# A change to a kernel

A Trainium2 kernel in raw Bass. Each change is traced through the code before it is run; then its result is given, and at the end why.

## The inputs

From the reference program:

~~~python
D_MODEL = 1024
BATCH = 1
SEQ = 1024
DEPTH = 1
HEAD_DIM = 64
NSA_HEADS = 4
NSA_KV_HEADS = 1
NSA_GROUP = NSA_HEADS // NSA_KV_HEADS
CMP_BLOCK = 32
CMP_STRIDE = 16
SEL_BLOCK = 32
SEL_TOPK = 4
WINDOW = 512
FORCE_SCORE = 1.0e4
S5_WIDTH = 256
S5_GROUP = 16
S5_GROUPS = S5_WIDTH // S5_GROUP
S5_STATE = 64
SB_HEADS = 4
D_FF = 2048
CONV_WIDTH = 3
Q_BLOCK = 128
NORM_EPS = 1e-6
NEG_INF = -1e30
N_BRANCHES = 3
NSA_Q = NSA_HEADS * HEAD_DIM
NSA_KV = NSA_KV_HEADS * HEAD_DIM
SB_WIDTH = SB_HEADS * HEAD_DIM
OFF_NSA_Q = 0
OFF_CMP = OFF_NSA_Q + NSA_Q
OFF_SEL = OFF_CMP + 2 * NSA_KV
OFF_WIN = OFF_SEL + 2 * NSA_KV
OFF_NSA_G = OFF_WIN + 2 * NSA_KV
OFF_S5 = OFF_NSA_G + NSA_HEADS * 3
OFF_SB = OFF_S5 + S5_WIDTH
OFF_MG = OFF_SB + 3 * SB_WIDTH
IN_COLS = OFF_MG + N_BRANCHES * D_MODEL
kernel_name = 'hybrid_nsa_s5_stickbreak_convffn'
~~~

The reference program's inputs, by name, type and shape:

~~~text
x: float32 [1, 1024, 1024]
norm_mix: float32 [1, 1024]
w_in: float32 [1, 1024, 4748]
nsa_q_gain: float32 [1, 64]
nsa_k_gain: float32 [1, 3, 64]
cmp_pe: float32 [1, 32, 64]
cmp_wk: float32 [1, 1, 32, 64, 64]
cmp_wv: float32 [1, 1, 32, 64, 64]
s5_a_re: float32 [1, 16, 64]
s5_a_im: float32 [1, 16, 64]
s5_log_dt: float32 [1, 16]
s5_b_re: float32 [1, 16, 64, 16]
s5_b_im: float32 [1, 16, 64, 16]
s5_c_re: float32 [1, 16, 16, 64]
s5_c_im: float32 [1, 16, 16, 64]
s5_d: float32 [1, 16, 16]
s5_w_glu: float32 [1, 256, 256]
w_br_nsa: float32 [1, 256, 1024]
w_br_s5: float32 [1, 256, 1024]
w_br_sb: float32 [1, 256, 1024]
w_out: float32 [1, 1024, 1024]
norm_ffn: float32 [1, 1024]
w_up: float32 [1, 1024, 4096]
conv_w: float32 [1, 3, 4096]
conv_b: float32 [1, 4096]
w_down: float32 [1, 2048, 1024]
~~~

## The kernel

This version passes the check below. Parts that the changes do not touch are left out, as marked.

~~~python
from contextlib import ExitStack
import concourse.bass as bass
from concourse import mybir
F32 = mybir.dt.float32
F32R = mybir.dt.float32r
BF16 = mybir.dt.bfloat16
I32 = mybir.dt.int32
ALU = mybir.AluOpType
ACT = mybir.ActivationFunctionType
AX = mybir.AxisListType
P = 128
D = 1024
L = 1024
KC = D // P
TB = L // P
HALF = 512
HD = 64
# ... lines 18 to 21 left out
FF = 2048
# ... lines 23 to 28 left out
GELU = ACT.Gelu_apprx_tanh
# ... lines 30 to 52 left out
NP = len(PANELS)
SLOT = 1280
SWAP = NP % 2
NKV = 268
KV_ORDER = (4, 5, 6, 7, 0, 1, 2, 3)
# ... lines 58 to 61 left out
def program(nc, x, norm_mix, w_in, nsa_q_gain, nsa_k_gain, cmp_pe, cmp_wk, cmp_wv,
            s5_a_re, s5_a_im, s5_log_dt, s5_b_re, s5_b_im, s5_c_re, s5_c_im, s5_d, s5_w_glu,
            w_br_nsa, w_br_s5, w_br_sb, w_out, norm_ffn, w_up, conv_w, conv_b, w_down, out, x2_dram):
    ctx = ExitStack()
    with ctx:
        def sb(name, shape, dt=F32, at=ctx):
            return at.enter_context(nc.sbuf_tensor(name, shape, dt))
        def sem(name):
# ... lines 70 to 75 stand in the diff
        wl = sb("wl", [P, 2, SLOT], F32R)
        zero1 = sb("zero1", [P, 1])
        ident = sb("ident", [P, P])
        ident16 = sb("ident16", [P, P], BF16)
# ... lines 80 to 82 left out
        cmp_mask = sb("cmp_mask", [P, TB, N_CMP], BF16)
        cmp_ok = sb("cmp_ok", [P, N_CMP])
        sel_m = sb("sel_m", [P, TB, N_SEL], BF16)
        sel_a = sb("sel_a", [P, TB, N_SEL], BF16)
        gain1 = sb("gain1", [P, KC])
        gain2 = sb("gain2", [P, KC])
# ... lines 89 to 93 left out
        rowss = sb("rowss", [P, 3, TB])
        gates = sb("gates", [P, TB, 12])
        small = sb("small", [P, 512])
        mix = ExitStack()
        merged = sb("merged", [P, 8, L], at=mix)
        first = ExitStack()
        first_h = sb("first_h", [P, 3, L], F32R, at=first)
        first_l = sb("first_l", [P, 3, L], F32R, at=first)
        first.close()
        arena1 = sb("arena1", [P, 6144], at=mix)
        mixT = sb("mixT", [P, 2, L], at=mix)
        arena2 = sb("arena2", [P, 2048], at=mix)
        arena3 = sb("arena3", [P, 4112], at=mix)
        branch = ExitStack()
        br_h = sb("br_h", [P, 2, L], F32R, at=branch)
        br_l = sb("br_l", [P, 2, L], F32R, at=branch)
        branch.close()
        work0 = sb("work0", [P, 4096], at=mix)
        mix.close()
        ffn = ExitStack()
# ... lines 114 to 124 stand in the diff
        uT = arena2[:, :].rearrange("p (a n) -> p a n", a=2)
        s5w = merged[:, :, :].rearrange("p a n -> p (a n)")
        u_chunk = s5w[:, 0:2048].rearrange("p (g s c) -> p g s c", g=16, s=8)
        y_chunk = s5w[:, 0:2048].rearrange("p (s g c) -> p s g c", s=8, g=16)
# ... lines 129 to 232 left out
        def S(name):
            if name not in sems:
                sems[name] = sem(name)
            return sems[name]
        def n_prod(kind, arg):
# ... lines 238 to 241 left out
            if kind == "kvg":
                return 1 if arg[1] == 0 else TB
# ... lines 244 to 249 left out
        for kind, arg in PANELS:
            n += n_prod(kind, arg)
            prod_after.append(n)
        def prod_before(p):
            return prod_after[p - 1] if p else 0
        landed, per_slot = [], [0, 0]
# ... lines 256 to 261 stand in the diff
            return list(range(max(0, n - 4), n + 1)) if br == "win" else list(range(n + 1))
        ROWS, PIECES = [], []
        for n in range(TB):
            for br in ("win", "sel"):
# ... lines 266 to 271 left out
        ROW_END = {end: row for row, (n, br, h, end) in enumerate(ROWS)}
        PARTNER = {(ROWS[row][:3], kb): i for i, (row, kb, nb, off) in enumerate(PIECES)}
        PV_OPS = [i for i, (row, *rest) in enumerate(PIECES) if ROWS[row][2] % 2]
        PV_EVEN = {i: PARTNER[ROWS[PIECES[i][0]][:2] + (ROWS[PIECES[i][0]][2] - 1,), PIECES[i][1]] for i in PV_OPS}
        PV_COUNT = {}
        for count, i in enumerate(PV_OPS):
# ... lines 278 to 289 left out
        PLAN = fills[0:4] + [("q", n) for n in range(TB)] + fills[4:14] + [("cs", 0), ("cs", 1), ("half", 0)] + fills[14:22]
        PLAN += [("split", 0)] + fills[22:40] + [("pc", 0), ("pc", 1), ("pvc", 0), ("pc", 2), ("pvc", 1), ("pc", 3), ("pvc", 2)]
# ... lines 292 to 297 left out
        for i in range(NPC + LAG_OUT + 1):
# ... lines 299 to 309 left out
                PLAN.append(("o", N_END[i - LAG_OUT]))
            take = round(len(rest) / (NPC - i)) if i < NPC else 0
            PLAN += rest[:take]
# ... lines 313 to 323 stand in the diff
                for t in tiles:
                    eng.dma_start(merged[:, t, :], x[0, t * P:(t + 1) * P, :]).then_inc(S(f"x_in{t}"), 16)
            load_gain = eng.dma_start(gain1[:, :], norm_mix[0].rearrange("(c p) -> p c", p=P),
# ... lines 327 to 329 left out
            def load(dst, src, name="const_in"):
                eng.dma_start(dst, src, allow_slow_non_contiguous=True).then_inc(S(name), 16)
# ... lines 332 to 341 left out
            def load_s5():
# ... lines 343 to 350 left out
                for ri, b in enumerate((s5_b_re, s5_b_im)):
                    load(braw[ri].rearrange("p (i c) -> p i c", c=16), b[0].rearrange("(i g) p c -> (g p) i c", g=2), "s5_in")
                for ri, c in enumerate((s5_c_re, s5_c_im)):
                    load(craw[ri].rearrange("p (m s) -> p m s", m=2), c[0].rearrange("(m a) c s -> (a c) m s", m=2), "s5_in")
            for p, (kind, arg) in enumerate(PANELS):
                if p >= 2:
                    eng.wait_ge(S("w_split"), p - 1)
                dst = raw[:, p % 2, :]
                landing = S(f"w_in{p % 2}")
                if kind == "col":
                    eng.dma_start(dst[:, 0:1024].rearrange("p (k n) -> p k n", k=KC),
                                  w_in[0, :, arg:arg + P].rearrange("(k p) n -> p k n", p=P)).then_inc(landing, 16)
                elif kind == "row":
# ... lines 364 to 372 left out
                elif kind == "merge":
                    b, j = arg
                    c0 = OFF_MG + b * D + j * P
                    eng.dma_start(dst[:, 0:1024].rearrange("p (k n) -> p k n", k=KC),
# ... lines 377 to 385 left out
                if p == 0:
                    load_x(range(4, TB))
# ... lines 388 to 411 left out
                if p == P_OUT + 3:
                    eng.wait_ge(S("mT_lo"), KC)
                    for hf in range(2):
                        eng.dma_start(merged[:, 4 * hf:4 * hf + 4, :],
                                      x[0, hf * HALF:(hf + 1) * HALF, :].rearrange("(t p) d -> p t d", p=P)
                                      ).then_inc(S("x_again"), 16)
# ... lines 418 to 424 stand in the diff
            eng.wait_ge(S("x2_part"), 16)
# ... lines 426 to 458 stand in the diff
            def then(ins):
                seq[0] += 1
                ins.then_inc(S("pool_seq"), 1)
# ... lines 462 to 473 left out
            def split(p, n, s_in, v_in, s_hi, s_lo):
                if s_in:
                    eng.wait_ge(s_in, v_in)
                    eng.tensor_tensor(wh[:, p, 0:n], raw[:, p, 0:n], zero1[:, 0:1].broadcast_to((P, n)),
                                      ALU.add).then_inc(s_hi[0], 1)
                eng.wait_ge(*s_hi)
                eng.tensor_tensor(wl[:, p, 0:n], raw[:, p, 0:n], wh[:, p, 0:n].bitcast(F32),
                                  ALU.subtract).then_inc(s_lo, 1)
            def split_panel(p):
                if p in HIGH_ON_ACT:
                    split(p % 2, n_elem(PANELS[p][0]), None, 0, (S("w_hi"), p + 1), S("w_split"))
# ... lines 485 to 487 left out
                split(p % 2, n_elem(PANELS[p][0]), S(f"w_in{p % 2}"), landed[p], (S("w_hi"), p + 1), S("w_split"))
# ... lines 489 to 497 left out
            select(cmp_mask[:, :, :], [[P, TB], [-16, N_CMP]], ALU.is_ge, NEG, -31, 1)
# ... lines 499 to 501 left out
            select(sel_m[:, :, :], [[P, TB], [-32, N_SEL]], ALU.is_ge, 0.0, -32, 1)
            then(eng.memset(sel_m[:, :, 0:1], 0.0))
            then(eng.memset(sel_a[:, :, :], 0.0))
            select(sel_a[:, :, :], [[P, TB], [-32, N_SEL]], ALU.is_ge, FORCE, -32, 1)
            select(sel_a[:, :, :], [[P, TB], [-32, N_SEL]], ALU.is_ge, -1.0, 0, 1)
            eng.memset(sel_a[:, :, 0:1], FORCE).then_inc(S("consts"), 1)
            split_panel(2)
            eng.wait_ge(S("n1xn"), TB)
# ... lines 510 to 516 left out
            then(eng.iota(kselT[64:65, :], pattern=[[1, L]], base=0, channel_multiplier=0,
                          allow_small_or_imprecise_dtypes=True))
            then(eng.iota(kwinT[64:65, :], pattern=[[1, L]], base=0, channel_multiplier=0,
                          allow_small_or_imprecise_dtypes=True))
            then(eng.memset(kselT[96:P, :], 1.0))
            select(kselT[96:P, :], [[1, L]], ALU.is_ge, 0.0, 0, -32)
            select(kselT[96:P, :], [[-1, L]], ALU.is_ge, 0.0, 31, 32)
# ... lines 524 to 533 left out
                then(eng.memset(qT[64:65, :, h, :], SLOPES[h]))
            eng.memset(zero1[:, :], 0.0).then_inc(S("nsa_consts"), 1)
            eng.wait_ge(S("nsa_consts"), 1)
            for p in range(P_NSAPROJ + 9, NP):
# ... lines 538 to 554 stand in the diff
            def mm3(out_, ah, al, bh, bl, first, last):
                mm(out_, ah, bh, start=first, stop=False, skip_group_check=True)
                mm(out_, ah, bl, start=False, stop=False, skip_group_check=True)
                return mm(out_, al, bh, start=False, stop=last, skip_group_check=True)
            def norm_transposes(tag, hf, groups=range(KC)):
                eng.wait_ge(S("ident_ready"), 1)
                for c in groups:
                    g = hf * KC + c
                    if g >= 8:
                        eng.wait_ge(S(tag + "lo"), g - 3)
                    elif tag == "n2":
                        eng.wait_ge(S("x2_part"), TB + g + 1)
# ... lines 567 to 574 left out
            def col_half(p, hf, bank, part=None, low=None):
                s = p % 2
                for kc in range(KC) if part is None else (2 * part, 2 * part + 1):
                    w = slice(kc * P, (kc + 1) * P)
                    t = slice(hf * HALF, (hf + 1) * HALF)
                    if low is not None:
                        eng.wait_ge(S("n1lo"), low + kc + 1)
                    ins = mm3(ps[:, bank, :], wh[:, s, w], wl[:, s, w], hTh[:, kc, t], hTl[:, kc, t],
                              kc == 0, kc == KC - 1)
                if part in (None, 3):
                    ins.then_inc(S("prod"), 1)
            def row_panels(p, bank_free):
                for i in range(2):
                    panel_ready(p + i)
                    s = (p + i) % 2
                    for b in range(4):
                        if i == 0:
                            bank_free(b)
                        for r in range(2):
                            tb = 2 * b + r
                            for k in range(4):
                                kc = 4 * i + k
# ... lines 597 to 619 left out
            def branch_half(q, hf):
# ... lines 621 to 630 left out
                elif q == 16:
                    eng.wait_ge(S("br_read"), 32)
                    eng.wait_ge(S("on_read"), TB)
# ... lines 634 to 846 left out
            for i in range(2):
                panel_ready(p + 3 + i)
                s = (p + 3 + i) % 2
                for tb in KV_ORDER:
# ... lines 851 to 856 left out
                    for k in range(4):
                        kc = 4 * i + k
# ... lines 859 to 926 left out
            for op in PLAN:
# ... lines 928 to 976 left out
                elif kind == "sc":
                    row, kb, nb, off = PIECES[n]
                    m, br, h = ROWS[row][:3]
                    kT, rows = (kselT, P) if br == "sel" else (kwinT, HD + 1)
# ... lines 981 to 1008 left out
                elif kind == "pv":
# ... lines 1010 to 1012 left out
                    if br == "win" and h == 1 and off == 0:
                        if m >= 2:
                            eng.wait_ge(S("on_read"), m - 1)
                        else:
                            eng.wait_ge(S("cmp_out"), TB)
# ... lines 1018 to 1029 left out
            for g in range(2):
                for i in range(4):
# ... lines 1032 to 1034 left out
                    for tb in (4, 5, 6, 7, 0, 1, 2, 3) if g == 0 and i == 0 else range(TB):
                        if i == 0:
                            if g:
                                eng.wait_ge(S("x2_part"), tb + 1)
                            elif tb < 2:
                                eng.wait_ge(S("th_done"), 47 + tb)
                            elif tb < 4:
                                eng.wait_ge(S("br_read"), 45 + tb)
                            else:
                                eng.wait_ge(S("p_exp"), NPC)
                                eng.wait_ge(S("on_read"), TB)
                        for k in range(2):
                            kc = 2 * i + k
                            eng.wait_ge(S("mT_lo"), kc + 1)
                            t = slice(tb * P, (tb + 1) * P)
                            w = slice(k * HALF, (k + 1) * HALF)
                            ah, al = (first_h[:, kc, t], first_l[:, kc, t]) if kc < 3 else (hTh[:, kc, t], hTl[:, kc, t])
                            ins = mm3(ps[:, tb, :], ah, al, wh[:, s, w], wl[:, s, w], kc == 0, kc == KC - 1)
# ... lines 1053 to 1056 left out
            def up_half(jj, u, k, hf, low=None):
                for kc in range(KC):
                    if low is not None:
                        eng.wait_ge(S("n2lo"), low + kc + 1)
                    w = slice(kc * P, (kc + 1) * P)
                    t = slice(hf * HALF, (hf + 1) * HALF)
                    ins = mm3(ps[:, 4 * u + 2 * k + hf, :], wh[:, k ^ SWAP, w], wl[:, k ^ SWAP, w],
                              hTh[:, kc, t], hTl[:, kc, t], kc == 0, kc == KC - 1)
                if hf:
# ... lines 1066 to 1081 stand in the diff
            up_half(0, 0, 1, 1)
            up_pair(0, 1, True)
# ... lines 1084 to 1109 stand in the diff
            seq = [0]
            def then(ins):
                seq[0] += 1
                ins.then_inc(S("act_seq"), 1)
                eng.wait_ge(S("act_seq"), seq[0])
            def norm_tiles(tag, source_ready, t0, t1):
                for tb in range(t0, t1 + 1):
                    if tb < t1:
# ... lines 1118 to 1122 left out
                    if tb > t0:
# ... lines 1124 to 1126 left out
            def norm_high(tag, gain, hf):
                for g in range(hf * KC, hf * KC + KC):
                    c = g % KC
                    eng.wait_ge(S(tag + "ps"), g + 1)
                    eng.activation(hTh[:, c, hf * HALF:(hf + 1) * HALF], ps[:, n_bank(g), :], ACT.Copy,
# ... lines 1132 to 1136 left out
            norm_tiles("n1", x_ready, 4, TB)
            norm_high("n1", gain1, 1)
            def evac(m):
                t = slice(m % 2 * HALF, (m % 2 + 1) * HALF)
                if m < 4:
                    dst = uT[:, m // 2, t]
                elif m < 12:
# ... lines 1144 to 1147 left out
                eng.activation(dst, ps[:, m % 4, :], ACT.Copy, scale=SCALE if 4 <= m < 8 else 1.0).then_inc(S("main_free"), 1)
            def panel_high(p):
# ... lines 1150 to 1152 left out
                eng.activation(wh[:, p % 2, 0:n], raw[:, p % 2, 0:n], ACT.Copy).then_inc(S("w_hi"), 1)
# ... lines 1154 to 1184 left out
            eng.activation(g_lag, ps[:, 0, 0:256], ACT.Copy).then_inc(S("lag_read"), 1)
            for b in range(4):
                eng.wait_ge(S("wst_ps"), b + 1)
                eng.activation(w_in_st[:, b // 2, b % 2 * 4:b % 2 * 4 + 4, :].rearrange("p i n -> p (i n)"),
                               ps[:, 4 + b, :], ACT.Copy).then_inc(S("wst_read"), 1)
# ... lines 1190 to 1221 left out
            for j in range(NJ + 2):
# ... lines 1223 to 1231 left out
                if j == S5_Y + 2:
                    for m in range(2):
                        eng.wait_ge(S("y_read"), 2 * m + 2)
                        eng.activation(mixT[:, m, :], mixT[:, m, :], GELU).then_inc(S("yg_ready"), 1)
# ... lines 1236 to 1250 left out
            for op in PLAN:
# ... lines 1252 to 1259 left out
                elif kind == "split":
                    eng.wait_ge(S("prod"), prod_after[merge_panel(7)])
                    eng.wait_ge(S("o_read"), 4)
                    for k in range(2):
                        eng.activation(br_h[:, k, :], mixT[:, k, :], ACT.Copy).then_inc(S("mix_hi"), 1)
# ... lines 1265 to 1277 left out
                elif kind == "exp":
# ... lines 1279 to 1282 left out
                    else:
                        eng.wait_ge(S("pvc_done"), TB)
# ... lines 1285 to 1292 left out
                elif kind == "tp":
# ... lines 1294 to 1297 left out
                    src = ps[:, 1, 0:nb * P]
                    if n % 4 >= 2:
                        src = src.rearrange("p (t d) -> p t d", d=HD)
                    eng.activation(pT_slot(n % 4, nb), src, ACT.Copy).then_inc(S("pT_read"), 1)
            def mixed_high(j):
                eng.wait_ge(S("merge_done"), 16 + 2 * j + 2)
                dst = first_h[:, j, :] if j < 3 else hTh[:, j, :]
                eng.activation(dst, merged[:, j, :], ACT.Copy, scale=0.5).then_inc(S("mT_hi"), 1)
# ... lines 1306 to 1311 left out
            for j in range(3, KC):
                mixed_high(j)
            x2_ready = lambda tb: eng.wait_ge(S("x2_part"), TB + tb + 1)
            norm_tiles("n2", x2_ready, 0, 4)
            norm_high("n2", gain2, 0)
            norm_tiles("n2", x2_ready, 4, TB)
            norm_high("n2", gain2, 1)
            def conv_first(j, jj, u, k, peeled):
                eng.wait_ge(S("up_done"), 4 * jj + (2 * u + k + 1))
                if not peeled:
                    eng.wait_ge(S("act_done"), 2 * jj + (u - 1))
                eng.activation(conv[:, u, k, :], ps[:, 4 * u + 2 * k:4 * u + 2 * k + 2, :].rearrange("p a b -> p (a b)"),
                               ACT.Identity, bias=convb[:, bass.ds(j + 16 * k, 1)],
                               scale=convw[:, 2, bass.ds(j + 16 * k, 1)]).then_inc(S("tap2"), 1)
            def ffn_pair(jj, u, peeled):
                j = 2 * jj + u
                conv_first(j, jj, u, 0, peeled)
                conv_first(j, jj, u, 1, peeled)
                eng.wait_ge(S("up_read"), 4 * jj + (2 * u + 1))
                eng.activation(conv[:, u, 0, :], conv[:, u, 0, :], GELU).then_inc(S("gelu_done"), 1)
            eng.wait_ge(S("const_in"), 16 * 9)
            for u in range(2):
                ffn_pair(0, u, True)
# ... lines 1335 to 1354 stand in the diff
            tt, ts, stt = eng.tensor_tensor, eng.tensor_scalar, eng.scalar_tensor_tensor
            def then(ins):
                seq[0] += 1
# ... lines 1358 to 1361 left out
            def norm_tiles(tag, t0, t1, before=lambda tb: None):
                for tb in range(t0, t1 + 1):
                    if tb < t1:
                        before(tb)
                        eng.wait_ge(S(tag + "ss"), tb + 1)
                        ts(rowss[:, 1, tb:tb + 1], rowss[:, 0, tb:tb + 1], 1.0 / D, EPS, ALU.mult, ALU.add
                           ).then_inc(S(tag + "ms"), 1)
                    if tb > t0:
# ... lines 1370 to 1374 left out
            def norm_low(tag, gain, hf):
                for g in range(hf * KC, hf * KC + KC):
                    c = g % KC
                    t = slice(hf * HALF, (hf + 1) * HALF)
                    eng.wait_ge(S(tag + "hi"), g + 1)
                    stt(hTl[:, c, t], ps[:, n_bank(g), :], gain[:, c:c + 1], hTh[:, c, t].bitcast(F32),
                        ALU.mult, ALU.subtract).then_inc(S(tag + "lo"), 1)
            def split_mixT():
                for k in range(2):
                    eng.wait_ge(S("mix_hi"), k + 1)
                    tt(br_l[:, k, :], mixT[:, k, :], br_h[:, k, :].bitcast(F32), ALU.subtract
# ... lines 1386 to 1388 left out
            norm_tiles("n1", 4, TB)
# ... lines 1390 to 1444 left out
            def evac(m, value):
# ... lines 1446 to 1448 left out
                src = ps[:, m % 4, :]
# ... lines 1450 to 1502 left out
            powers(e_pow, p_rev, b_bar, (ALU.subtract, ALU.add)).then_inc(S("e_ready"), 1)
# ... lines 1504 to 1521 left out
            powers(c_pow, p_nat, c_own, (ALU.add, ALU.subtract)).then_inc(S("c_pow"), 1)
# ... lines 1523 to 1578 left out
            def merge(q, halves=(0, 1)):
                p = merge_panel(q)
                th = th_s5 if q < 7 else th_nsa
                for hf in halves:
# ... lines 1583 to 1587 left out
                    stt(dst, th[:, t], 1.0, ps[:, bank, :], ALU.add, ALU.mult).then_inc(S("br_read"), 1)
# ... lines 1589 to 1651 left out
            for i, tb in enumerate(KV_ORDER):
                eng.wait_ge(S("prod"), prod_before(P_NSAPROJ + 4) + i + 1)
                eng.tensor_copy(kv_tok[:, tb, :], ps[:, tb, 0:256])
                if i % 4 == 3:
                    t0 = KV_ORDER[i - 3]
                    eng.tensor_copy(gates[:, t0:t0 + 4, :], ps[:, t0:t0 + 4, 256:NKV]).then_inc(S("kv_read"), 1)
# ... lines 1658 to 1673 left out
            tt(kvv, kvv, over(kgain[:, 1:3, :].unsqueeze(1), (P, TB, 2, HD)), ALU.mult).then_inc(S("k_normed"), 1)
# ... lines 1675 to 1693 left out
            stt(kcn, kcn, small[0:N_CMP, 163:164], kgain[0:N_CMP, 0, :], ALU.mult, ALU.mult).then_inc(S("kcmp_normed"), 1)
# ... lines 1695 to 1767 left out
            for op in PLAN:
# ... lines 1769 to 1795 left out
                elif kind == "o":
                    end = {m: i for i, m in N_END.items()}[n]
                    eng.wait_ge(S("pv_nsa"), PV_COUNT[end])
                    eng.wait_ge(S("cmp_out"), TB)
# ... lines 1800 to 1802 left out
            eng.wait_ge(S("on_read"), TB)
            eng.wait_ge(S("prod"), prod_after[P_SBMERGE + 7])
            for k in range(2):
                then(eng.tensor_copy(br_h[:, k, :], mixT[:, k, :]))
                tt(br_l[:, k, :], mixT[:, k, :], br_h[:, k, :].bitcast(F32), ALU.subtract).then_inc(S("br_ready"), 1)
            def mixed_low(j):
                eng.wait_ge(S("mT_hi"), j + 1)
                high, low = (first_h[:, j, :], first_l[:, j, :]) if j < 3 else (hTh[:, j, :], hTl[:, j, :])
                stt(low, merged[:, j, :], 0.5, high.bitcast(F32), ALU.mult, ALU.subtract).then_inc(S("mT_lo"), 1)
# ... lines 1812 to 1815 left out
            for j in range(3, KC):
# ... lines 1817 to 1822 left out
            for tb in range(TB):
# ... lines 1824 to 1826 left out
            norm_tiles("n2", 0, 4, lambda tb: x2_part(1, tb + 2))
            x2_part(1, 6)
            x2_part(1, 7)
            norm_low("n2", gain2, 0)
            norm_tiles("n2", 4, TB)
            norm_low("n2", gain2, 1)
            def taps(jj, u, k):
                j = 2 * jj + u
                buf = conv[:, u, k, :]
                src = ps[:, 4 * u + 2 * k:4 * u + 2 * k + 2, :].rearrange("p a b -> p (a b)")
                eng.wait_ge(S("tap2"), 4 * jj + (2 * u + k + 1))
                stt(buf[:, 1:L], src[:, 0:L - 1], convw[:, 1, bass.ds(j + 16 * k, 1)], buf[:, 1:L],
                    ALU.mult, ALU.add).then_inc(S("tap1"), 1)
                eng.wait_ge(S("tap1"), 4 * jj + (2 * u + k + 1))
                stt(buf[:, 2:L], src[:, 0:L - 2], convw[:, 0, bass.ds(j + 16 * k, 1)], buf[:, 2:L],
                    ALU.mult, ALU.add).then_inc(S("up_read"), 1)
            def ffn_pair(jj, u):
                for k in range(2):
                    taps(jj, u, k)
                eng.wait_ge(S("up_read"), 4 * jj + (2 * u + 2))
                eng.wait_ge(S("gelu_done"), 2 * jj + (u + 1))
# ... lines 1848 to 1876 stand in the diff
def kernel(**inputs):
    import numpy as _np
    import concourse.bacc as _bacc
# ... lines 1880 to 1883 left out
    for name in _INS:
        a = _np.ascontiguousarray(inputs[name])
        arrays[f"in_{name}"] = a
        args.append(nc.dram_tensor(f"in_{name}", a.shape, _mybir.dt.from_np(a.dtype), kind="ExternalInput").ap())
    out = nc.dram_tensor("out_x", (1, L, D), F32, kind="ExternalOutput").ap()
    x2 = nc.dram_tensor("x2_keep", (L, D), F32, kind="Internal").ap()
# ... lines 1890 to 1892 left out
~~~

## The check

Each version is built for the chip and then run in the instruction-level simulator with its race detector on. The run must end, and the outputs must be finite and agree with the reference within bounds. A version can fail by a data race, a semaphore race, a deadlock, NaN or inf, wrong values, a read of memory that it has not written, or a refusal by the build. The simulator fills memory that was never written with NaN and refuses most reads of bytes that still belong to an earlier tile.

## Change 1, to the kernel above

~~~diff
--- before.py
+++ after.py
@@ -70,6 +70,9 @@
             return ctx.enter_context(nc.semaphore(name))
         ps = ctx.enter_context(nc.psum_tensor("ps", [P, 8, HALF], F32))
         hTh = sb("hTh", [P, KC, L], F32R)
+        plain = ExitStack()
+        low32 = sb("low32", [P, KC, L], at=plain)
+        plain.close()
         hTl = sb("hTl", [P, KC, L], F32R)
         raw = sb("raw", [P, 2, SLOT])
         wh = sb("wh", [P, 2, SLOT], F32R)
@@ -114,11 +117,13 @@
         act = sb("act", [P, 16, L], at=ffn)
         conv = sb("conv", [P, 2, 2, L], at=ffn)
         early = ExitStack()
-        early_h = sb("early_h", [P, 2, L], F32R, at=early)
-        early_l = sb("early_l", [P, 2, L], F32R, at=early)
+        early_h = sb("early_h", [P, 4, HALF], F32R, at=early)
+        early_l = sb("early_l", [P, 4, HALF], F32R, at=early)
         early.close()
         res1 = sb("res1", [P, TB, HALF], at=ffn)
         ffn.close()
+        vflat = res1[:, :, :].rearrange("p a b -> p (a b)")
+        vsum = [vflat[:, 1024 * i:1024 * (i + 1)] for i in range(4)]
         res = [conv[:, :, :, :].rearrange("p a b (c n) -> p (a b c) n", n=HALF), res1[:, :, :]]
         xn = [arena1[:, 1024 * i:1024 * (i + 1)] for i in range(6)]
         w_mix = {0: w_br_nsa, 1: w_br_s5, 2: w_br_sb}
@@ -256,6 +261,7 @@
         for p, (kind, arg) in enumerate(PANELS):
             per_slot[p % 2] += 32 if kind == "merge" else 16
             landed.append(per_slot[p % 2])
+        v_dram = nc.dram_tensor("v_down", (4, FF // 2, HALF), F32, kind="Internal").ap()
         lag_dram = nc.dram_tensor("lag_keep", (16, 16, S5_CHUNK, 16), F32, kind="Internal").ap()
         block = ctx.enter_context(nc.Block())
         def blocks(br, n):
@@ -313,11 +319,34 @@
             rest = rest[take:]
         def n_bank(g):
             return g if g < 8 else 4 + g % 4
-        def dn_consumed(eng, d):
-            if d % 8 == 7:
-                eng.wait_ge(S("y_ready"), 8 * (d // 8 + 1))
+        DN_LEFT = ["a11", "a12", "n2", "s1", "s3", "s4", "a22"]
+        DN_RIGHT = [("w", 0, 0), ("w", 1, 0), ("v", 1), ("v", 0), ("v", 2), ("w", 1, 1), ("v", 3)]
+        DN_SUM = {2: 0, 3: 4, 5: 8}
+        NPAIR, NPIECE = 28, 56
+        whf, wlf = [x[:, :, :].rearrange("p a n -> p (a n)") for x in (wh, wl)]
+        def dn_slot(c):
+            s = (c + 2 * SWAP) % 5
+            return slice(s * HALF, (s + 1) * HALF)
+        def dn_raw(c):
+            return raw[:, (c // 2 % 2) ^ SWAP, c % 2 * HALF:(c % 2 + 1) * HALF]
+        def dn_consumed(eng, c):
+            if c % 8 == 7:
+                eng.wait_ge(S("y_ready"), 4 * (c // 8 + 1))
             else:
-                eng.wait_ge(S("dn_used"), d + 1 - d // 8)
+                eng.wait_ge(S("dn_used"), c + 1 - c // 8)
+        def dn_split(f):
+            u, hf = f % 4, f // 4 % 2
+            if f < 2:
+                return early_h[:, 2 * u:2 * u + 2, :], early_l[:, 2 * u:2 * u + 2, :]
+            t = slice(hf * HALF, (hf + 1) * HALF)
+            return hTh[:, 2 * u:2 * u + 2, t], hTl[:, 2 * u:2 * u + 2, t]
+        def dn_plain(f):
+            return low32[:, 2 * (f % 4):2 * (f % 4) + 2, f // 4 % 2 * HALF:(f // 4 % 2 + 1) * HALF]
+        def act_part(k, hf, u):
+            return act[:, 8 * k + 2 * u:8 * k + 2 * u + 2, hf * HALF:(hf + 1) * HALF]
+        def dn_direct(f):
+            k, hf = {0: (0, 0), 1: (1, 0), 4: (0, 0), 6: (1, 1)}[f // 4]
+            return act_part(k, hf, f % 4)
         @block.sync
         def _(eng):
             def load_x(tiles):
@@ -418,7 +447,7 @@
             def load_up(j, k):
                 eng.dma_start(raw[:, k ^ SWAP, 0:1024].rearrange("p (k n) -> p k n", k=KC),
                               w_up[0, :, bass.ds(j * P + k * FF, P)].rearrange("(k p) n -> p k n", p=P)
-                              ).then_inc(S(f"up_in{k}"), 16)
+                              ).then_inc(S(f"fw_in{k}"), 16)
             for k in range(2):
                 eng.wait_ge(S("w_split"), NP - 1 + k)
                 load_up(0, k)
@@ -426,33 +455,63 @@
             for hf in range(2):
                 eng.dma_start(x2_dram[hf * HALF:(hf + 1) * HALF, :].rearrange("(t p) d -> p t d", p=P),
                               merged[:, 4 * hf:4 * hf + 4, :]).then_inc(S("x2_saved"), 16)
-            with eng.Fori(1, 16) as j:
+            def load_v(u):
+                rows = lambda k: slice(k * D + u * 256, k * D + (u + 1) * 256)
+                if u:
+                    eng.wait_ge(S("v_saved"), 64 * u)
+                for i, (k, g) in enumerate(((0, 0), (0, 1), (1, 1), (1, 0))):
+                    eng.dma_start(vsum[i].rearrange("p (k n) -> p k n", k=2),
+                                  w_down[0, rows(k), g * HALF:(g + 1) * HALF].rearrange("(k p) n -> p k n", p=P)
+                                  ).then_inc(S("v_in"), 16)
+            def save_v(u):
+                eng.wait_ge(S("v_sum"), 4 * (u + 1))
+                for i, v in enumerate((0, 2, 1, 3)):
+                    eng.dma_start(v_dram[v, u * 256:(u + 1) * 256, :].rearrange("(k p) n -> p k n", p=P),
+                                  vsum[i].rearrange("p (k n) -> p k n", k=2)).then_inc(S("v_saved"), 16)
+            for j in range(1, 16):
                 for k in range(2):
-                    eng.wait_ge(S("up_split"), 2 * j + (k - 1))
+                    eng.wait_ge(S("fw_split"), 2 * j + (k - 1))
                     load_up(j, k)
-            for d in range(16):
-                g, i = d // 8, d % 8
-                if d < 2:
-                    eng.wait_ge(S("up_split"), 31 + d)
+                if 2 <= j < 14 and j % 3 == 2:
+                    load_v(j // 3)
+                if 2 <= j < 14 and j % 3 == 1:
+                    save_v(j // 3 - 1)
+            def load_res(i):
+                g, hf = i // 2, i % 2
+                eng.dma_start(res[g][:, 4 * hf:4 * hf + 4, :],
+                              x2_dram[hf * HALF:(hf + 1) * HALF, g * HALF:(g + 1) * HALF]
+                              .rearrange("(t p) d -> p t d", p=P)).then_inc(S("res_in" if i else "res_in0"), 16)
+            for f in range(NPAIR):
+                m, u = f // 4, f % 4
+                if f < 2:
+                    eng.wait_ge(S("fw_split"), 31 + f)
                 else:
-                    eng.wait_ge(S("dn_split"), d - 1)
-                eng.dma_start(raw[:, (d % 2) ^ SWAP, 0:1024].rearrange("p (k n) -> p k n", k=2),
-                              w_down[0, i * 256:(i + 1) * 256, g * HALF:(g + 1) * HALF]
-                              .rearrange("(k p) n -> p k n", p=P)).then_inc(S(f"dn_in{d % 2}"), 16)
-                if d == 3:
+                    eng.wait_ge(S("fw_split"), 32 + 2 * (f - 1))
+                kind, *at = DN_RIGHT[m]
+                if kind == "w":
+                    k, g = at
+                    src = w_down[0, k * D + u * 256:k * D + (u + 1) * 256, g * HALF:(g + 1) * HALF]
+                else:
+                    eng.wait_ge(S("v_saved"), 256)
+                    src = v_dram[at[0], u * 256:(u + 1) * 256, :]
+                eng.dma_start(raw[:, (f % 2) ^ SWAP, 0:1024].rearrange("p (k n) -> p k n", k=2),
+                              src.rearrange("(k p) n -> p k n", p=P)).then_inc(S(f"fw_in{f % 2}"), 16)
+                if f == 4:
                     eng.wait_ge(S("act_done"), 16)
-                    eng.wait_ge(S("dn_used"), 1)
+                    eng.wait_ge(S("dn_used"), 4)
                     eng.wait_ge(S("x2_saved"), 32)
-                    for r in range(2):
-                        eng.dma_start(res[r], x2_dram[:, r * HALF:(r + 1) * HALF]
-                                      .rearrange("(t p) d -> p t d", p=P)).then_inc(S("res_in"), 16)
-            for g in range(2):
-                for q in range(4):
-                    eng.wait_ge(S("y_added"), 8 * g + 2 * q + 2)
-                    eng.dma_start(out[0, q * 256:(q + 1) * 256, g * HALF:(g + 1) * HALF]
-                                  .rearrange("(t p) d -> p t d", p=P), res[g][:, 2 * q:2 * q + 2, :]
-                                  ).then_inc(S("stored"), 16)
-            eng.wait_ge(S("stored"), 128)
+                if f in (4, 6, 8, 10):
+                    load_res({4: 0, 6: 2, 8: 3, 10: 1}[f])
+            for m, g, hf in ((1, 0, 0), (4, 1, 1), (5, 1, 0)):
+                eng.wait_ge(S("y_added"), 4 * (m + 1))
+                eng.dma_start(out[0, hf * HALF:(hf + 1) * HALF, g * HALF:(g + 1) * HALF]
+                              .rearrange("(t p) d -> p t d", p=P), res[g][:, 4 * hf:4 * hf + 4, :]
+                              ).then_inc(S("stored"), 16)
+            for t0, t1 in ((4, 6), (6, 7), (7, 8)):
+                eng.wait_ge(S("y_added"), 20 + t1)
+                eng.dma_start(out[0, t0 * P:t1 * P, 0:HALF].rearrange("(t p) d -> p t d", p=P),
+                              res[0][:, t0:t1, :]).then_inc(S("stored"), 16)
+            eng.wait_ge(S("stored"), 96)
         @block.gpsimd
         def _(eng):
             seq = [0]
@@ -538,17 +597,25 @@
                 split_panel(p)
             for k in range(2):
                 eng.wait_ge(S("prod"), prod_after[NP - 2 + k])
-                split(k ^ SWAP, 1024, S(f"up_in{k}"), 16, (S("up_hi"), k + 1), S("up_split"))
-            with eng.Fori(1, 16) as j:
+                split(k ^ SWAP, 1024, S(f"fw_in{k}"), 16, (S("fw_hi"), k + 1), S("fw_split"))
+            def sum_v(u, i):
+                w11, w12, w22, w21 = vsum
+                to, a, b = ((w11, w11, w12), (w12, w12, w22), (w22, w11, w22), (w21, w22, w21))[i]
+                if i == 0:
+                    eng.wait_ge(S("v_in"), 64 * (u + 1))
+                else:
+                    eng.wait_ge(S("v_sum"), 4 * u + i)
+                eng.tensor_tensor(to, a, b, ALU.add).then_inc(S("v_sum"), 1)
+            for j in range(1, 16):
                 for k in range(2):
                     eng.wait_ge(S("up_done"), 2 * j + (k - 1))
-                    split(k ^ SWAP, 1024, S(f"up_in{k}"), 16 * j + 16, (S("up_hi"), 2 * j + (k + 1)), S("up_split"))
-            for d in range(16):
-                if d < 2:
-                    eng.wait_ge(S("up_done"), 31 + d)
-                else:
-                    dn_consumed(eng, d - 2)
-                split((d % 2) ^ SWAP, 1024, S(f"dn_in{d % 2}"), 16 * (d // 2 + 1), (S("dn_hi"), d + 1), S("dn_split"))
+                    split(k ^ SWAP, 1024, S(f"fw_in{k}"), 16 * j + 16, (S("fw_hi"), 2 * j + (k + 1)), S("fw_split"))
+                    if 2 <= j < 13 and j % 3 != 1:
+                        sum_v(j // 3 - (j % 3 == 0), 2 * (j % 3 == 0) + k)
+            for c in range(NPIECE):
+                eng.wait_ge(S("fw_hi"), 33 + c)
+                eng.tensor_tensor(wlf[:, dn_slot(c)], dn_raw(c), whf[:, dn_slot(c)].bitcast(F32), ALU.subtract
+                                  ).then_inc(S("fw_split"), 1)
         @block.tensor
         def _(eng):
             mm = eng.matmul
@@ -1066,16 +1133,16 @@
                     ins.then_inc(S("up_done"), 1)
             def up_pair(jj, u, peeled):
                 for k in range(2):
-                    eng.wait_ge(S("up_split"), 4 * jj + (2 * u + k + 1))
+                    eng.wait_ge(S("fw_split"), 4 * jj + (2 * u + k + 1))
                     if not peeled:
                         eng.wait_ge(S("up_read"), 4 * jj + (2 * u + k - 3))
                     for hf in range(2):
                         up_half(jj, u, k, hf)
             norm_transposes("n2", 0)
-            eng.wait_ge(S("up_split"), 1)
+            eng.wait_ge(S("fw_split"), 1)
             up_half(0, 0, 0, 0, low=0)
             norm_transposes("n2", 1, range(4))
-            eng.wait_ge(S("up_split"), 2)
+            eng.wait_ge(S("fw_split"), 2)
             up_half(0, 0, 1, 0)
             norm_transposes("n2", 1, range(4, KC))
             up_half(0, 0, 0, 1, low=8)
@@ -1084,26 +1151,24 @@
             with eng.Fori(1, 8) as jj:
                 for u in range(2):
                     up_pair(jj, u, False)
-            for d in range(16):
-                g, i = d // 8, d % 8
-                eng.wait_ge(S("dn_split"), d + 1)
-                for tb in range(TB):
-                    if i == 0:
-                        if g:
-                            eng.wait_ge(S("y_added"), tb + 1)
+            for c in range(NPIECE):
+                m, kc, f = c // 8, c % 8, c // 2
+                ah, al = dn_split(f)
+                eng.wait_ge(S("fw_split"), 33 + c)
+                if c % 2 == 0:
+                    eng.wait_ge(S("dn_x"), f + 1)
+                for tb in range(4):
+                    if kc == 0:
+                        if m < 2:
+                            eng.wait_ge(S("up_read"), 29 + 2 * m + tb // 2)
                         else:
-                            eng.wait_ge(S("up_read"), 30 if tb < 4 else 31 if tb < 6 else 32)
-                    for k in range(2):
-                        cg = 2 * d + k
-                        if tb == 0:
-                            eng.wait_ge(S("dn_x"), cg + 1)
-                        t = slice(tb * P, (tb + 1) * P)
-                        w = slice(k * HALF, (k + 1) * HALF)
-                        ah, al = (early_h[:, cg, t], early_l[:, cg, t]) if cg < 2 else (hTh[:, cg % 8, t], hTl[:, cg % 8, t])
-                        ins = mm3(ps[:, tb, :], ah, al, wh[:, (d % 2) ^ SWAP, w], wl[:, (d % 2) ^ SWAP, w], cg % 16 == 0, cg % 16 == 15)
-                    if i == 7:
+                            eng.wait_ge(S("y_added"), 4 * (m - 2) + tb + 1)
+                    t = slice(tb * P, (tb + 1) * P)
+                    ins = mm3(ps[:, 4 * (m % 2) + tb, :], ah[:, c % 2, t], al[:, c % 2, t],
+                              whf[:, dn_slot(c)], wlf[:, dn_slot(c)], m in (0, 1, 3) and kc == 0, kc == 7)
+                    if kc == 7:
                         ins.then_inc(S("y_ready"), 1)
-                if i < 7:
+                if kc < 7:
                     ins.then_inc(S("dn_used"), 1)
         @block.scalar
         def _(eng):
@@ -1335,20 +1400,50 @@
             with eng.Fori(1, 7) as jj:
                 for u in range(2):
                     ffn_pair(jj, u, False)
-            for cg in range(2):
-                eng.wait_ge(S("act_done"), 14)
-                eng.activation(early_h[:, cg, :], act[:, cg, :], ACT.Copy).then_inc(S("dn_hi_x"), 1)
-            for u in range(2):
-                ffn_pair(7, u, False)
-            for cg in range(2, 32):
-                if cg >= 8:
-                    dn_consumed(eng, cg // 2 - 4)
+            def dn_high(f):
+                m, u = f // 4, f % 4
+                high = dn_split(f)[0]
+                if m < 2:
+                    eng.wait_ge(S("act_done"), 8 * m + 2 * u + 2)
+                if 2 <= f < 8:
+                    eng.wait_ge(S("up_done"), 32)
+                elif f >= 8:
+                    dn_consumed(eng, 2 * (f - 8) + 1)
+                if m in DN_SUM:
+                    eng.wait_ge(S("dn_sum"), DN_SUM[m] + u + 1)
+                elif m == 4:
+                    eng.wait_ge(S("dn_in_place"), u + 1)
+                src = dn_plain(f) if m in DN_SUM else dn_direct(f)
+                eng.activation(high, src, ACT.Copy).then_inc(S("dn_hi_x"), 1)
+            def dn_weight_high(c):
+                if c < 5:
+                    eng.wait_ge(S("up_done"), 31 + (c > 2))
                 else:
-                    eng.wait_ge(S("act_done"), cg + 1)
-                    eng.wait_ge(S("up_done"), 32)
-                if cg == 8:
-                    eng.wait_ge(S("act_done"), 16)
-                eng.activation(hTh[:, cg % 8, :], act[:, cg % 16, :], ACT.Copy).then_inc(S("dn_hi_x"), 1)
+                    dn_consumed(eng, c - 5)
+                f = c // 2
+                eng.wait_ge(S(f"fw_in{f % 2}"), 256 + 16 * (f // 2 + 1))
+                eng.activation(whf[:, dn_slot(c)], dn_raw(c), ACT.Copy).then_inc(S("fw_hi"), 1)
+            eng.wait_ge(S("v_saved"), 256)
+            for f in range(2):
+                dn_high(f)
+            ffn_pair(7, 0, False)
+            conv_first(15, 7, 1, 0, False)
+            for c in range(3):
+                dn_weight_high(c)
+            conv_first(15, 7, 1, 1, False)
+            eng.wait_ge(S("up_read"), 31)
+            eng.activation(conv[:, 1, 0, :], conv[:, 1, 0, :], GELU).then_inc(S("gelu_done"), 1)
+            dn_high(2)
+            dn_weight_high(3)
+            dn_high(3)
+            dn_weight_high(4)
+            for f in range(4, 7):
+                dn_high(f)
+            for c in range(5, NPIECE):
+                dn_weight_high(c)
+                f = (c + 8) // 2
+                if c % 2 == 0 and f < NPAIR:
+                    dn_high(f)
         @block.vector
         def _(eng):
             seq = [0]
@@ -1848,29 +1943,60 @@
                 tt(act[:, bass.ds(2 * jj + u, 1), :].rearrange("p a b -> p (a b)"), conv[:, u, 0, :], conv[:, u, 1, :],
                    ALU.mult).then_inc(S("act_done"), 1)
             eng.wait_ge(S("x2_saved"), 32)
-            def act_low(cg):
-                eng.wait_ge(S("dn_hi_x"), cg + 1)
-                high, low = (early_h[:, cg, :], early_l[:, cg, :]) if cg < 2 else (hTh[:, cg % 8, :], hTl[:, cg % 8, :])
-                tt(low, act[:, cg % 16, :], high.bitcast(F32), ALU.subtract).then_inc(S("dn_x"), 1)
+            def dn_sum(f):
+                m, u = f // 4, f % 4
+                if m not in DN_SUM:
+                    return
+                a11, a12, a21, a22 = [act_part(k, hf, u) for hf in range(2) for k in range(2)]
+                whole = dn_plain(f)
+                dn_consumed(eng, 2 * (f - 8) + 1)
+                if m == 2:
+                    eng.wait_ge(S("dn_in_place"), u + 1)
+                    ins = stt(whole, a11, -1.0, a22, ALU.mult, ALU.subtract)
+                elif m == 3:
+                    ins = tt(whole, a22, a21, ALU.subtract)
+                else:
+                    eng.wait_ge(S("dn_in_place"), u + 1)
+                    ins = tt(whole, a11, a12, ALU.add)
+                ins.then_inc(S("dn_sum"), 1)
+            def dn_low(f):
+                high, low = dn_split(f)
+                eng.wait_ge(S("dn_hi_x"), f + 1)
+                src = dn_plain(f) if f // 4 in DN_SUM else dn_direct(f)
+                tt(low, src, high.bitcast(F32), ALU.subtract).then_inc(S("dn_x"), 1)
+            def dn_in_place(u):
+                a11, a12, a21, a22 = [act_part(k, hf, u) for hf in range(2) for k in range(2)]
+                tt(a11, a11, a21, ALU.subtract)
+                tt(a12, a22, a12, ALU.subtract).then_inc(S("dn_in_place"), 1)
+            def y_out(m):
+                g, hf = [(0, 0), (0, 0), (1, 0), (1, 1), (1, 1), (1, 0), (0, 1)][m]
+                if m == 0:
+                    eng.wait_ge(S("res_in0"), 16)
+                elif m == 2:
+                    eng.wait_ge(S("res_in"), 48)
+                for tb in range(4):
+                    eng.wait_ge(S("y_ready"), 4 * m + tb + 1)
+                    eng.wait_ge(S("y_added"), 4 * m)
+                    a = res[g][:, 4 * hf + tb, :]
+                    tt(a, a, ps[:, 4 * (m % 2) + tb, :], ALU.subtract if g else ALU.add).then_inc(S("y_added"), 1)
             with eng.Fori(0, 7) as jj:
                 for u in range(2):
                     ffn_pair(jj, u)
-            for cg in range(2):
-                act_low(cg)
+            for f in range(2):
+                dn_low(f)
             for u in range(2):
                 ffn_pair(7, u)
-            def y_out(g):
-                for tb in range(TB):
-                    eng.wait_ge(S("y_ready"), 8 * g + tb + 1)
-                    a = res[g][:, tb, :]
-                    tt(a, a, ps[:, tb, :], ALU.add).then_inc(S("y_added"), 1)
-            for cg in range(2, 22):
-                act_low(cg)
-            eng.wait_ge(S("res_in"), 32)
-            y_out(0)
-            for cg in range(22, 32):
-                act_low(cg)
-            y_out(1)
+            eng.wait_ge(S("act_done"), 16)
+            for f in range(2, NPAIR):
+                if f >= 11 and f % 4 == 3:
+                    y_out((f - 11) // 4)
+                if f + 1 < NPAIR:
+                    dn_sum(f + 1)
+                dn_low(f)
+                if 4 <= f < 8:
+                    dn_in_place(f - 4)
+            y_out(5)
+            y_out(6)
 _INS = ['x', 'norm_mix', 'w_in', 'nsa_q_gain', 'nsa_k_gain', 'cmp_pe', 'cmp_wk', 'cmp_wv',
         's5_a_re', 's5_a_im', 's5_log_dt', 's5_b_re', 's5_b_im', 's5_c_re', 's5_c_im', 's5_d', 's5_w_glu',
         'w_br_nsa', 'w_br_s5', 'w_br_sb', 'w_out', 'norm_ffn', 'w_up', 'conv_w', 'conv_b', 'w_down']
~~~

### Trace

1. The hunks in order.
   - `low32` is allocated at the address that `hTl` then takes.
   - `early_h/l` become [P,4,HALF]; `vsum` is four 1024-column views of `res1`.
   - `v_dram` is a new DRAM tensor.
   - Helpers: 28 operand pairs `f`, 56 weight pieces `c`, five 512-column weight slots `dn_slot`, and `dn_split/dn_plain/dn_direct`.
   - Sync: `up_in`, `dn_in` merge into `fw_in`; `load_v`, `save_v`, `load_res` and the stores are new.
   - Pool: `up_hi/dn_hi` merge into `fw_hi` and `up_split/dn_split` into `fw_split`; `sum_v` is added; the down-phase high part leaves Pool.
   - TensorE: seven products, banks `4*(m%2)+tb`.
   - ScalarE: `dn_high`, `dn_weight_high`, the latter incrementing `fw_hi`.
   - VectorE: `dn_sum`, `dn_in_place`, seven `y_out`.

2. Algebra. With a(hf,k) and w(k,g), `sum_v` gives w11+w12, w12+w22, w11+w12+w22 and the sum of all four. `save_v` order (0,2,1,3) stores them as v0, v2, v1, v3. In place, a11 becomes a11-a21 and a12 becomes a22-a12. The products are m0=a11·w11, m1=a12·w21, m2=-(a11-a21+a22)·v1, m3=(a22-a21)·v0, m4=(a11-a21)·v2, m5=(a11-a21+a22-a12)·w22, m6=a22·v3. The even banks hold m0, m0+m2, m0+m2+m4, then m6 more. The odd banks restart at m3 and add m5.

3. Do the outputs match? Block (hf0,g1) subtracts m0+m2 and m3+m5: the w11 terms cancel, w12 leaves -a11, w22 leaves -a12. Block (hf1,g1) subtracts m3 and m0+m2+m4: w12 leaves -a21, w22 leaves -a22. Block (hf1,g0) adds m0+m2+m4+m6: w11 leaves a21, w21 leaves a22, the rest cancels. Block (hf0,g0) adds m0 and m1. The algebra is right. Start flags at m in (0,1,3) match the Trainium skill's PSUM page: without the first flag a matmul adds where the bit is set, and VectorE reads leave the bits alone.

4. The v pipeline. `load_v(u)` runs at j=2,5,8,11. `sum_v` runs at j=2,3 (u=0), 5,6, 8,9 and 11,12 (u=3), with i=0..3. `save_v` runs at j=4,7,10,13. At j=2 Pool waits `v_in` 64; Sync issues those loads after `fw_split` 4, which Pool made at j=1, so no cycle exists. At j=4 Sync waits `v_sum` 4, made at j=3. `load_v(u)` waits `v_saved` 64u. The last total is 4·4·16=256, matching the wait of ScalarE and Sync.

5. `res1` holds vsum, then early parts (2048+2048 columns), then the residual. ScalarE waits `v_saved` 256 before `dn_high(0)`; VectorE follows through `dn_hi_x`. The residual goes in at f=6 and 8, after `dn_used` 4 at f==4, which covers c=0..3 and so f=0,1. `conv` gets a residual only after `act_done` 16. These are ordered.

6. `low32` against `hTl`. `dn_sum(8)` writes chunks 0:2, half 0, after `dn_consumed(1)`; TensorE reached c=1 only after every up matmul. `dn_sum(12)` waits for c=9, f=4, the same place. `dn_low` overwrites the plain sum after `dn_hi_x`, elementwise in place. `dn_in_place(u)` follows `dn_low(4+u)`, hence every direct reader of old a11, a12. `dn_sum` m=2 and m=5 and `dn_high` m=4 wait `dn_in_place`. Closed.

7. PSUM. m=0 waits `up_read` 29,29,30,30 and m=1 waits 31,31,32,32, which are the taps of the bank pairs. m>=2 waits `y_added` 4(m-2)+tb+1. `y_out(m)` for m up to 4 sits at f=4m+11: `y_out(0)` needs c<=7, f<=3; `y_out(4)` at f=27 needs f<=19. There is no deadlock. `res_in` 48 needs Sync at f=10, `fw_split` 50, reachable before `y_out(2)`.

8. Weight slots. With SWAP=1, c=0,1,2 take flat columns 1024:2560, and up slot k=1 is 0:1024, so a wait of `up_done` 31 suffices. With SWAP=0, c=2 would take 1024:1536 and touch k=1's 1280:2304. The panel list that fixes SWAP is left out, so no fault is charged here. c=3,4 wait `up_done` 32.

9. `fw_hi` now has two producers. Pool increments it for values 1 to 32; the last split is j=15, k=1: `wait_ge(up_done, 30)`, `fw_in1` 256, a high `tensor_tensor` with `then_inc`, then `eng.wait_ge(*s_hi)` with 32. ScalarE increments it in `dn_weight_high(c)`, first at c=0. Is c=0 ordered after Pool's 32nd increment?

10. For c=0 ScalarE waits `up_done` 31 and `fw_in0` 256+16. The DMA for f=0 was issued after `fw_split` 31+0=31. TensorE's 31st up group waits `fw_split` 31 only; the wait of 32 comes after it in TensorE's order. Earlier ScalarE waits include `up_done` 31 in `conv_first(15,7,1,0)`, `up_read` 29, `act_done` values up to 14, and `v_saved`, none behind split 32. So all ScalarE knows is split 31. Pool's high for k=1 may still be in flight when ScalarE increments.

11. With the count at 31, Pool's wait for 32 can then be met by its own increment or by ScalarE's for c=0. If ScalarE's meets it, the low `tensor_tensor` may read `wh` before the high part has landed. The usual schedule has Pool far ahead, since the 31st up group takes 48 matmuls after split 31, but that is timing and not an ordering wait. From c=2 on, the f=1 DMA waits `fw_split` 32, so only c=0 and c=1 are exposed.

12. `fw_split` has one producer. `fw_in{f}` loads for f>=2 wait 32+2(f-1), so both pieces of f-2 have been split. Stores total 6·16=96. These close.

13. Weighing. Algebra, buffers and banks hold up. The fault that stands is the shared `fw_hi`: Pool's wait of 32 and ScalarE's first two increments are unordered. It depends on no unusual numbers, only on the detector judging order rather than timing. The forecast is a semaphore race, with a real remaining chance that the detector accepts the actual order.

Verdict before the run: it fails with a semaphore race (chance of passing: 37 in 100).

### Result

The version failed with a semaphore race.

~~~text
SemaphoreRace: Activation (I-9138) increments semaphore 149:fw_hi from 32 to 33 and is not ordered after Pool (I-919)'s wait for it >= 32, which can be met by Pool (I-917) (incremented it to 32) and also by this update: on hardware the wait may pass after either.
~~~

## Trying a fix

Steps 9 to 11 found it: I-917 is Pool's high part with the 32nd `fw_hi`, I-919 its wait, and I-9138 is `dn_weight_high(0)`. ScalarE must learn of split 32 before that increment; Pool's `fw_split` 32 follows the wait.

~~~diff
--- before.py
+++ after.py
@@ -1429,4 +1429,5 @@
             ffn_pair(7, 0, False)
             conv_first(15, 7, 1, 0, False)
+            eng.wait_ge(S("fw_split"), 32)
             for c in range(3):
                 dn_weight_high(c)
~~~

Pool raises `fw_split` to 32 only after its wait for `fw_hi` 32, so every increment by ScalarE now follows that wait. Pool needs `up_done` 30 and `fw_in1` 256 for it, neither of which waits on a down weight, so no cycle appears. No count changes. The remaining risk is a second fault behind the first: the slot choice that rests on the left-out parity of the panel list, or a buffer shared late in the down phase. Chance of passing: 82 in 100.

The patched version passed the check.

The pass confirms that ordering ScalarE's first increments of `fw_hi` behind split 32 closes the reported race; the patched version was not run on a chip. It cures the fault and keeps the whole change. It gives up only the overlap of the high parts for c=0 and c=1 with Pool's last up split, since c=2 already waited for it through the f=1 DMA. A wait for `fw_hi` 32 at the same place would also order them.

## Why change 1 failed

For a wait for at least a count, another producer's increment is safe when it is ordered after that wait, or after the increments that the wait counted. ScalarE's first increment was ordered after neither. Before the change, `up_hi` and `dn_hi` were separate and both raised by Pool alone in this phase.

On a chip the early wake-up is possible, but harm is unclear. The low part reads partitions the same Q7 core wrote, and the Trainium skill's GPSIMD page names only the different-core case. Not run.

The trace in hindsight. Steps 9 and 10 decided it, and they hold. Step 11's 2·8·3=48 matmuls and its limit to c=0 and c=1 also hold; the message names only the increment from 32 to 33, which is c=0. The result settles the doubt in step 13: the detector judged order, not the likely timing. Step 8 leaned on the left-out panel list for SWAP and charged nothing; the patched version keeps the same slot code, so its pass settles that for the simulator. Step 11's stale read of `wh` is a possibility that no run showed.

To carry over. When two phases' semaphores are merged and the later phase moves to another engine, check that the new producer's first increment is ordered, for each wait of the earlier phase on whichever engine it stands, after that wait or after all the increments that it counts, and not only after the increment before the last.
